# Forget-gate projection with high and low weights packed in one stationary block, and first-pair Q/K high parts written by the scalar engine

A Trainium2 kernel in raw Bass, reviewed for correctness before it was run.

## The reference

~~~python
import jax, jax.numpy as jnp
from jax import lax
import numpy as np
D_MODEL = 1024
BATCH = 1
SEQ = 512
DEPTH = 1
HEAD_DIM = 64
N_HEADS_SB = 8
N_HEADS_FOX = 8
D_SB = N_HEADS_SB * HEAD_DIM
D_FOX = N_HEADS_FOX * HEAD_DIM
D_FF = 2816
CONV_WIDTH = 3
Q_BLOCK = 128
LN_EPS = 1e-5
DEEPNORM_ALPHA = (2.0 * DEPTH) ** 0.25
DEEPNORM_BETA = (8.0 * DEPTH) ** -0.25
FORGET_BIAS_MEAN = 3.0
SPLIT_SIZES = (D_SB, D_SB, D_SB, D_FOX, D_FOX, D_FOX, N_HEADS_FOX, D_MODEL, D_MODEL)
SPLIT_POINTS = tuple(int(v) for v in np.cumsum(SPLIT_SIZES)[:-1])
N_IN = int(sum(SPLIT_SIZES))
kernel_name = 'hybrid_stickbreak_fox_convglu_deepnorm'
def layer_norm(x, g, b):
    xf = x.astype(jnp.float32)
    mean = jnp.mean(xf, axis=-1, keepdims=True)
    var = jnp.mean(jnp.square(xf - mean), axis=-1, keepdims=True)
    y = (xf - mean) * lax.rsqrt(var + LN_EPS)
    return (y * g.astype(jnp.float32) + b.astype(jnp.float32)).astype(x.dtype)
def split_heads(t, n_heads):
    b, s, _ = t.shape
    return t.reshape(b, s, n_heads, HEAD_DIM).transpose(0, 2, 1, 3)
def merge_heads(t):
    b, h, s, d = t.shape
    return t.transpose(0, 2, 1, 3).reshape(b, s, h * d)
def stick_breaking_attention(q, k, v):
    seq = q.shape[2]
    scale = HEAD_DIM ** -0.5
    outs = []
    for i in range(seq // Q_BLOCK):
        end = (i + 1) * Q_BLOCK
        qb = q[:, :, i * Q_BLOCK:end]
        kb, vb = k[:, :, :end], v[:, :, :end]
        z = jnp.einsum('bhqd,bhkd->bhqk', qb, kb).astype(jnp.float32) * scale
        q_pos = jnp.arange(i * Q_BLOCK, end)
        k_pos = jnp.arange(end)
        strict = k_pos[None, :] < q_pos[:, None]
        log_beta = jax.nn.log_sigmoid(z)
        log_one_minus = jnp.where(strict, jax.nn.log_sigmoid(-z), 0.0)
        suffix = lax.cumsum(log_one_minus, axis=3, reverse=True) - log_one_minus
        weights = jnp.where(strict, jnp.exp(log_beta + suffix), 0.0)
        outs.append(jnp.einsum('bhqk,bhkd->bhqd', weights.astype(vb.dtype), vb))
    return jnp.concatenate(outs, axis=2)
def forgetting_attention(q, k, v, cum_log_f):
    seq = q.shape[2]
    scale = HEAD_DIM ** -0.5
    outs = []
    for i in range(seq // Q_BLOCK):
        end = (i + 1) * Q_BLOCK
        qb = q[:, :, i * Q_BLOCK:end]
        kb, vb = k[:, :, :end], v[:, :, :end]
        c_q = cum_log_f[:, :, i * Q_BLOCK:end]
        c_k = cum_log_f[:, :, :end]
        z = jnp.einsum('bhqd,bhkd->bhqk', qb, kb).astype(jnp.float32) * scale
        z = z + c_q[..., :, None] - c_k[..., None, :]
        q_pos = jnp.arange(i * Q_BLOCK, end)
        k_pos = jnp.arange(end)
        causal = k_pos[None, :] <= q_pos[:, None]
        p = jax.nn.softmax(jnp.where(causal, z, -jnp.inf), axis=-1)
        outs.append(jnp.einsum('bhqk,bhkd->bhqd', p.astype(vb.dtype), vb))
    return jnp.concatenate(outs, axis=2)
def causal_depthwise_conv(u, w_conv, b_conv):
    seq = u.shape[1]
    u_pad = jnp.pad(u, ((0, 0), (CONV_WIDTH - 1, 0), (0, 0)))
    y = b_conv
    for tap in range(CONV_WIDTH):
        y = y + w_conv[tap] * u_pad[:, tap:tap + seq]
    return y
def setup_inputs(seed: int = 0) -> dict:
    key = jax.random.key(seed)
    ks = jax.random.split(key, 16)
    f32 = jnp.float32
    x = jax.random.normal(ks[0], (BATCH, SEQ, D_MODEL), f32)
    col_scale = np.ones((N_IN,), np.float32)
    bounds = (0,) + SPLIT_POINTS + (N_IN,)
    for idx in (2, 5):
        col_scale[bounds[idx]:bounds[idx + 1]] = DEEPNORM_BETA
    bias_offset = np.zeros((N_IN,), np.float32)
    bias_offset[bounds[6]:bounds[7]] = FORGET_BIAS_MEAN
    w_in = jax.random.normal(ks[1], (DEPTH, D_MODEL, N_IN), f32) * D_MODEL ** -0.5 * jnp.asarray(col_scale)
    b_in = 0.02 * jax.random.normal(ks[2], (DEPTH, N_IN), f32) + jnp.asarray(bias_offset)
    w_proj_sb = jax.random.normal(ks[3], (DEPTH, D_SB, D_MODEL), f32) * D_SB ** -0.5 * DEEPNORM_BETA
    w_proj_fox = jax.random.normal(ks[4], (DEPTH, D_FOX, D_MODEL), f32) * D_FOX ** -0.5 * DEEPNORM_BETA
    w_out = jax.random.normal(ks[5], (DEPTH, D_MODEL, D_MODEL), f32) * D_MODEL ** -0.5 * DEEPNORM_BETA
    ln1_g = 1.0 + 0.02 * jax.random.normal(ks[6], (DEPTH, D_MODEL), f32)
    ln1_b = 0.02 * jax.random.normal(ks[7], (DEPTH, D_MODEL), f32)
    w_up = jax.random.normal(ks[8], (DEPTH, D_MODEL, 2 * D_FF), f32) * D_MODEL ** -0.5
    w_conv = jax.random.normal(ks[9], (DEPTH, CONV_WIDTH, D_FF), f32) * CONV_WIDTH ** -0.5
    b_conv = 0.02 * jax.random.normal(ks[10], (DEPTH, D_FF), f32)
    w_down = jax.random.normal(ks[11], (DEPTH, D_FF, D_MODEL), f32) * D_FF ** -0.5 * DEEPNORM_BETA
    ln2_g = 1.0 + 0.02 * jax.random.normal(ks[12], (DEPTH, D_MODEL), f32)
    ln2_b = 0.02 * jax.random.normal(ks[13], (DEPTH, D_MODEL), f32)
    return {'x': x, 'w_in': w_in, 'b_in': b_in, 'w_proj_sb': w_proj_sb,
            'w_proj_fox': w_proj_fox, 'w_out': w_out, 'ln1_g': ln1_g, 'ln1_b': ln1_b,
            'w_up': w_up, 'w_conv': w_conv, 'b_conv': b_conv, 'w_down': w_down,
            'ln2_g': ln2_g, 'ln2_b': ln2_b}
def reference(x, w_in, b_in, w_proj_sb, w_proj_fox, w_out, ln1_g, ln1_b,
              w_up, w_conv, b_conv, w_down, ln2_g, ln2_b):
    for l in range(DEPTH):
        h = jnp.einsum('bsd,dn->bsn', x, w_in[l]) + b_in[l]
        q_sb, k_sb, v_sb, q_fx, k_fx, v_fx, f_logit, g_sb, g_fx = jnp.split(h, SPLIT_POINTS, axis=-1)
        o_sb = stick_breaking_attention(split_heads(q_sb, N_HEADS_SB),
                                        split_heads(k_sb, N_HEADS_SB),
                                        split_heads(v_sb, N_HEADS_SB))
        cum_log_f = lax.cumsum(jax.nn.log_sigmoid(f_logit.astype(jnp.float32)), axis=1)
        o_fx = forgetting_attention(split_heads(q_fx, N_HEADS_FOX),
                                    split_heads(k_fx, N_HEADS_FOX),
                                    split_heads(v_fx, N_HEADS_FOX),
                                    cum_log_f.transpose(0, 2, 1))
        y_sb = jnp.einsum('bse,ed->bsd', merge_heads(o_sb), w_proj_sb[l])
        y_fx = jnp.einsum('bse,ed->bsd', merge_heads(o_fx), w_proj_fox[l])
        merged = jax.nn.sigmoid(g_sb) * y_sb + jax.nn.sigmoid(g_fx) * y_fx
        mix = jnp.einsum('bsd,de->bse', merged, w_out[l])
        x = layer_norm(DEEPNORM_ALPHA * x + mix, ln1_g[l], ln1_b[l])
        u = jnp.einsum('bsd,df->bsf', x, w_up[l])
        u_gate, u_val = jnp.split(u, 2, axis=-1)
        a = jax.nn.gelu(causal_depthwise_conv(u_gate, w_conv[l], b_conv[l]), approximate=False) * u_val
        ffn = jnp.einsum('bsf,fd->bsd', a, w_down[l])
        x = layer_norm(DEEPNORM_ALPHA * x + ffn, ln2_g[l], ln2_b[l])
    return x
_drawn_inputs = setup_inputs
def setup_inputs(seed=0):
    import zlib
    import numpy as np
    out = dict(_drawn_inputs(seed))
    spreads = {}
    factors = {'ln1_b': 2.741, 'b_conv': 8.0, 'ln2_g': 2.892, 'ln2_b': 2.747}
    for name, (base, spread) in spreads.items():
        noise = np.random.default_rng([zlib.crc32(name.encode()), seed]).standard_normal(out[name].shape)
        drawn = base * np.exp(spread * noise) if base else spread * noise
        out[name] = __import__('jax').numpy.asarray(drawn.astype(out[name].dtype))
    for name, factor in factors.items():
        out[name] = (out[name] * factor).astype(out[name].dtype)
    return out
~~~

## The kernel before

This version passed the check below.

Parts that the change does not touch are left out, as marked.

~~~python
import concourse.bass as bass
from concourse import mybir
from contextlib import ExitStack
P = 128
D_MODEL = 1024
SEQ = 512
HEAD_DIM = 64
D_SB = 512
D_FOX = 512
N_FORGET = 8
D_FF = 2816
CONV_WIDTH = 3
LN_EPS = 1e-5
ALPHA = 2.0 ** 0.25
KB = D_MODEL // P
SB = SEQ // P
FB = D_FF // P
PAIRS = D_SB // P
HALVES = 2 * PAIRS
NG = 2 * KB
BIG = 1e30
N_F = KB
N_QK0 = N_F + 1
N_PAIR = N_QK0 + 4
# ... lines 25 to 37 left out
FILLS = fills_of_halves()
FIRST = [N_PAIR + sum(map(len, FILLS[:h])) for h in range(HALVES + 1)]
TAIL = HALVES - 1
# ... lines 41 to 54 left out
FILL_BANKS, MIXED_BANKS = banks_of_halves()
QK_BLOCK = {(h // 2 + 1, index): FIRST[h] + k for h in range(HALVES) for k, (kind, index) in enumerate(FILLS[h])
            if kind == "qk"}
N_MERGE = FIRST[HALVES]
N_UP = N_MERGE + KB
N_DOWN = N_UP + 2 * FB
N_BLOCKS = N_DOWN + FB
W_SLOTS = 4
RESIDENT = 5
COL_QK = 0
COL_G = COL_QK + 4 * PAIRS
COL_F = COL_G + NG
COL_CW = COL_F + 1
COL_CB = COL_CW + CONV_WIDTH * FB
COL_SEL = COL_CB + FB
COL_MASK = COL_SEL + 6
N_COLS = COL_MASK + N_FORGET
KEY_OFF = [0, 640, 1024, 512]
QUERY_OFF = [896, 1024, 512, 0]
FLAT = 1280
MASKED = ([(768, 2)], [(384, 1), (1152, 1)])
def layer(nc, xT, x_tok, w_stream, w_out, cols, rows, square, out):
    f32, f32r, bf16 = mybir.dt.float32, mybir.dt.float32r, mybir.dt.bfloat16
    ACT, ALU, AX = mybir.ActivationFunctionType, mybir.AluOpType, mybir.AxisListType
    ds = bass.ds
    K = 1024
# ... lines 81 to 97 left out
    a_lo = at("a_lo", [P, W_SLOTS + 1, SEQ], f32r, area_x + 10 * K)
    oT_hi = at("oT_hi", [P, KB, SEQ], f32r, area_o)
    oT_lo = at("oT_lo", [P, KB, SEQ], f32r, area_o + 16 * K)
    x1T_hi = at("x1T_hi", [P, KB, SEQ], f32r, area_o)
    x1T_lo = at("x1T_lo", [P, KB, SEQ], f32r, area_o + 16 * K)
    xT_raw = at("xT_raw", [P, KB, SEQ], f32, area_g)
    f_e = at("f_e", [P, SEQ], f32, area_g + 16 * K)
    f_min = at("f_min", [P, SEQ], f32, area_g + 18 * K)
    f_log = at("f_log", [P, SEQ], f32, area_g + 20 * K)
    f_zero = at("f_zero", [P, SEQ], f32, area_g + 22 * K)
    f_cum = at("f_cum", [P, SEQ], f32, area_g)
    f_hi = at("f_hi", [P, SEQ], f32r, area_g + 2 * K)
    f_lo = at("f_lo", [P, SEQ], f32r, area_g + 28 * K)
    f_tmp = at("f_tmp", [P, SEQ], f32, area_g + 30 * K)
    g_all = at("g_all", [P, NG, SEQ], f32, area_g)
    x1 = at("x1", [P, SB, D_MODEL], f32, area_g)
    ln_rows = at("ln_rows", [P, 4, D_MODEL], f32, area_g + 16 * K)
    v_all = at("v_all", [P, SB, 1024], f32, area_a)
    sb_ql = [at("sb_ql0", [P, SEQ], f32r, area_a + 22 * K), at("sb_ql1", [P, SEQ], f32r, area_g + 24 * K)]
    k_lo = at("k_lo", [P, SEQ], f32r, area_a + 24 * K)
    sb_q = [at("sb_q0", [P, SEQ], f32r, area_a + 16 * K), at("sb_q1", [P, SEQ], f32r, area_a + 18 * K)]
    sb_k = [at("sb_k0", [P, SEQ], f32r, area_a + 20 * K), at("sb_k1", [P, SEQ], f32r, area_a + 26 * K)]
    fx_q = [at("fx_q0", [P, SEQ], f32r, area_c + 5952), at("fx_q1", [P, SEQ], f32r, area_g + 28 * K)]
    fx_k = [at("fx_k0", [P, SEQ], f32r, area_c + 5952 + 2 * K), at("fx_k1", [P, SEQ], f32r, area_g + 30 * K)]
    q_bias_rows = at("q_bias_rows", [P, 2, SEQ], f32r, area_a + 66 * K)
    k_bias_rows = at("k_bias_rows", [P, 2, SEQ], f32r, area_a + 28 * K)
# ... lines 124 to 164 left out
    assert COL_MASK + N_FORGET == N_COLS and 4 * N_COLS <= 576
    def plain(ap):
        return ap.bitcast(f32)
    with ExitStack() as ctx:
        ps = ctx.enter_context(nc.psum_tensor("ps", [P, 8 * 512], f32))
        def bank(i):
            return ps[:, 512 * i:512 * (i + 1)]
        SB_PS, FX_PS = 0, 3 * 512
        def sem(name):
            return ctx.enter_context(nc.semaphore(name))
# ... lines 175 to 179 left out
        wout_in = [sem(f"wout_in{k}") for k in range(KB)]
        last_in = [sem(f"last_in{k}") for k in range(RESIDENT)]
        tok_in = [sem(f"tok_in{s}") for s in range(SB)]
        stored = sem("stored")
        first_hi, warm_set = sem("first_hi"), sem("warm_set")
        hi_ready, lo_ready = sem("hi_ready"), sem("lo_ready")
        wout_hi_done, wout_split = sem("wout_hi_done"), sem("wout_split")
        block_done = sem("block_done")
        xhi_ready, xlo_ready = sem("xhi_ready"), sem("xlo_ready")
        const_ready = sem("const_ready")
        v_summed = sem("v_summed")
        v_ready = sem("v_ready")
        f_absed, f_exped, f_lned = sem("f_absed"), sem("f_exped"), sem("f_lned")
        f_mined, f_logged, f_cumed = sem("f_mined"), sem("f_logged"), sem("f_cumed")
        f_split, f_lo_done, f_part, f_ready = sem("f_split"), sem("f_lo_done"), sem("f_part"), sem("f_ready")
        block_read = sem("block_read")
        qk_hi_done, qk_split = sem("qk_hi_done"), sem("qk_split")
        v_hi_done, v_split = sem("v_hi_done"), sem("v_split")
        sel_ready = sem("sel_ready")
        sb_scored, sb_turned, sb_mixed = sem("sb_scored"), sem("sb_turned"), sem("sb_mixed")
        sb_masked = sem("sb_masked")
        sb_absed, sb_relued, sb_exped, sb_lned = sem("sb_absed"), sem("sb_relued"), sem("sb_exped"), sem("sb_lned")
        sb_summed, sb_logged, sb_weighed = sem("sb_summed"), sem("sb_logged"), sem("sb_weighed")
        sb_w_hi, sb_w_split = sem("sb_w_hi"), sem("sb_w_split")
        fx_scored, fx_turned, fx_mixed = sem("fx_scored"), sem("fx_turned"), sem("fx_mixed")
# ... lines 205 to 217 left out
        x1_turned, x1_hi_done, x1_split = sem("x1_turned"), sem("x1_hi_done"), sem("x1_split")
        cv_biased, cv_one, cv_done, gelu_done = sem("cv_biased"), sem("cv_one"), sem("cv_done"), sem("gelu_done")
        act_ready, a_hi_done, a_split = sem("act_ready"), sem("a_hi_done"), sem("a_split")
        STACK = 4 * 16
        N_RESIDENT = N_BLOCKS - RESIDENT
        FREE_MERGE = 4
        FREE_ACT = 2
        block = ctx.enter_context(nc.Block())
        def rows_of(e):
            return slice(HEAD_DIM * e, HEAD_DIM * (e + 1))
        def other_rows(e):
            return rows_of(1 - e)
        def v_of_pair(pair, b):
            return v_all[:, :, ds(pair * P + D_SB * b, P)].rearrange("p s (e d) -> p s e d", e=2)
        def a_slot(f):
            return f % W_SLOTS if f < FB - 1 else W_SLOTS
        @block.sync
        def _(sp):
            def load(n, slot):
                sp.dma_start(w_raw[:, slot, :], w_stream[ds(n, 1), :, :].rearrange("o p c -> p (o c)")
                             if not isinstance(n, int) else w_stream[n, :, :]).then_inc(raw_in[slot], 16)
            def load_x(k):
                sp.dma_start(xT_raw[:, k, :], xT[k, :, :]).then_inc(x_in[k], 16)
            sp.dma_start(xT_raw[:, 0, :], xT[0, :, :]).then_inc(x_in[0], 16)
            sp.dma_start(w_raw[:, 0, 0:512], w_stream[0, :, 0:512]).then_inc(first_in, 16)
            sp.dma_start(w_raw[:, 0, 512:1024], w_stream[0, :, 512:1024]).then_inc(raw_in[0], 16)
            for k in range(1, W_SLOTS):
                load_x(k)
                load(k, k)
            for k in range(W_SLOTS, KB):
                load_x(k)
            sp.dma_start(col[:], cols).then_inc(const_in, 16)
            sp.dma_start(ident[:], square[:, 0, :]).then_inc(const_in, 16)
            sp.dma_start(sq_raw[:], square).then_inc(const_in, 16)
# ... lines 252 to 254 left out
            def load_when_free(n):
                sp.wait_ge(block_done, n - (W_SLOTS - 1))
                load(n, n % W_SLOTS)
            def stack(b):
                for e in range(2):
                    own, other = rows_of(e), other_rows(e)
                    q, k = (sb_q[e], sb_k[e]) if b == 0 else (fx_q[e], fx_k[e])
                    k_other = k_lo[own, :] if b == 0 else k_bias_rows[own, e, :]
                    sp.dma_start(plain(q[other, :]), plain(q[own, :])).then_inc(stack_in[b], 16)
                    sp.dma_start(plain(k[other, :]), plain(k_other)).then_inc(stack_in[b], 16)
            for n in range(W_SLOTS, N_PAIR + 3):
                load_when_free(n)
# ... lines 267 to 269 left out
            for h in range(HALVES):
                pair = (h + 1) // 2
                for k in range(len(FILLS[h])):
                    load_when_free(FIRST[h] + 3 + k)
                    if h % 2 == 0 and k == 0:
                        sp.wait_ge(qk_split, pair * 4 + 4)
                        stack(1)
                    if h % 2 == 1 and h < TAIL and k == 2:
                        sp.wait_ge(qk_split, pair * 4 + 2)
                        stack(0)
            load_when_free(N_MERGE + 3)
# ... lines 281 to 295 left out
            with sp.Fori(0, n_loop) as i:
                for j in range(4):
                    sp.wait_ge(block_done, 4 * i + (N_UP + 1 + j))
                    load(4 * i + (N_UP + 4 + j), (N_UP + j) % 4)
            for n in range(N_UP + 4 + 4 * n_loop, N_DOWN + 4):
                load_when_free(n)
            for r in range(2, 4):
                load_row(r)
            sp.wait_ge(block_done, N_DOWN)
            for k in range(RESIDENT):
                sp.dma_start(r_raw[:, k, :], w_stream[N_RESIDENT + k, :, :]).then_inc(last_in[k], 16)
            n_loop = (N_RESIDENT - N_DOWN - 4) // 4
            with sp.Fori(0, n_loop) as i:
                for j in range(4):
                    sp.wait_ge(block_done, 4 * i + (N_DOWN + 1 + j))
                    load(4 * i + (N_DOWN + 4 + j), (N_DOWN + j) % 4)
            for n in range(N_DOWN + 4 + 4 * n_loop, N_RESIDENT):
# ... lines 313 to 320 left out
        def _(pool):
            def low(n, slot):
                pool.wait_ge(hi_ready, n + 1)
                for half_ in range(2):
                    cs = slice(512 * half_, 512 * (half_ + 1))
                    lo = nc.gpsimd.tensor_tensor(w_lo[:, slot, cs], w_raw[:, slot, cs], plain(w_hi[:, slot, cs]),
                                                 ALU.subtract)
                lo.then_inc(lo_ready, 1)
            def v_low(pair):
                for b in range(2):
                    pool.wait_ge(v_hi_done, pair * 2 + (b + 1))
                    nc.gpsimd.tensor_tensor(v_parts[:, b, :, :, 1, :], v_of_pair(pair, b),
                                            plain(v_parts[:, b, :, :, 0, :]), ALU.subtract).then_inc(v_split, 1)
            assert (N_PAIR + 3) % 4 == 0
            pool.wait_ge(first_hi, 1)
            with pool.Fori(0, (N_PAIR + 3) // 4) as i:
                for j in range(4):
                    low(4 * i + j, j)
            pool.wait_ge(v_ready, 2 * SB)
            for h in range(HALVES):
                for n in range(FIRST[h] + 3, FIRST[h + 1] + 3):
                    if n <= N_MERGE:
                        low(n, n % 4)
                    if h % 2 == 0 and n == FIRST[h] + 3:
                        v_low(h // 2)
            low(N_MERGE + 1, (N_MERGE + 1) % 4)
            with pool.Fori(0, 2) as i:
                for j in range(4):
                    d = 4 * i + j
                    low(4 * i + (N_MERGE + 2 + j), (N_MERGE + 2 + j) % 4)
                    pool.wait_ge(wout_hi_done, d + 1)
                    row_block = (slice(None), ds(d, 1))
                    nc.gpsimd.tensor_tensor(wout_lo[row_block].rearrange("p o c -> p (o c)"),
                                            wout_raw[row_block].rearrange("p o c -> p (o c)"),
                                            plain(wout_hi[row_block].rearrange("p o c -> p (o c)")),
                                            ALU.subtract).then_inc(wout_split, 1)
            n_loop = (N_RESIDENT - N_UP - 2) // 4
            with pool.Fori(0, n_loop) as i:
# ... lines 359 to 362 left out
            for k in range(RESIDENT):
                pool.wait_ge(hi_ready, N_RESIDENT + k + 1)
                nc.gpsimd.tensor_tensor(r_lo[:, k, :], r_raw[:, k, :], plain(r_hi[:, k, :]),
                                        ALU.subtract).then_inc(lo_ready, 1)
        @block.scalar
        def _(act):
            def table(index):
                act.add_instruction(mybir.InstLoadActFuncSet(
                    name=nc.get_next_instruction_name(), act_func_set_id=index,
                    engine=mybir.EngineType.Activation))
            def arrived(n, slot, turn):
                act.wait_ge(raw_in[slot], turn * 16 + 16)
            def high(n, slot, turn, used):
                arrived(n, slot, turn)
                if used is not None:
                    act.wait_ge(block_done, used)
                nc.scalar.activation(w_hi[:, slot, :], w_raw[:, slot, :], ACT.Copy).then_inc(hi_ready, 1)
            def high_in_order(n):
                high(n, n % 4, n // 4, n - 3 if n >= 4 else None)
            table(SET_LN_EXP)
            for k in range(KB):
                act.wait_ge(x_in[k], 16)
                nc.scalar.activation(xT_hi[:, k, :], xT_raw[:, k, :], ACT.Copy).then_inc(xhi_ready, 1)
                if k > 0:
                    high_in_order(k)
                    continue
                arrived(0, 0, 0)
                nc.scalar.activation(w_hi[:, 0, 512:1024], w_raw[:, 0, 512:1024], ACT.Copy).then_inc(hi_ready, 1)
            for n in range(N_F, N_F + 3):
                high_in_order(n)
            high_in_order(N_F + 3)
            act.wait_ge(block_done, N_F + 1)
            act.wait_ge(const_in, 48)
            nc.scalar.activation(f_e[:], bank(0), ACT.Abs, bias=col[:, COL_F:COL_F + 1]).then_inc(f_absed, 1)
            act.wait_ge(f_absed, 1)
            nc.scalar.activation(f_e[:], f_e[:], ACT.Exp, scale=-1.0).then_inc(f_exped, 1)
            act.wait_ge(f_exped, 1)
            nc.scalar.activation(f_e[:], f_e[:], ACT.Ln, bias=1.0).then_inc(f_lned, 1)
            def read_qk(pair, j, bank_, done, free):
                act.wait_ge(block_done, done)
                if free is not None:
                    act.wait_ge(qk_split, free)
                bias = (q_bias if j % 2 == 0 else col)[:, ds(pair * 4 + j, 1)]
                nc.scalar.activation(qk_t[:, j % 2, :], bank(bank_), ACT.Identity, bias=bias,
                                     scale=HEAD_DIM ** -0.5 if j % 2 == 0 else 1.0).then_inc(block_read, 1)
            act.wait_ge(const_ready, 1)
            for j in range(4):
                if j < 3:
                    high_in_order(N_QK0 + j + 3)
                read_qk(0, j, 6 + j % 2, N_QK0 + j + 1, j - 1 if j >= 2 else None)
            high_in_order(N_PAIR + 2)
            def read_fill(h, k):
                kind, index = FILLS[h][k]
                if kind == "gate":
                    act.wait_ge(block_done, FIRST[h] + k + 1)
                    nc.scalar.activation(g_all[:, index, :], bank(FILL_BANKS[h][k]), ACT.Identity,
                                         bias=col[:, COL_G + index:COL_G + index + 1]).then_inc(block_read, 1)
                else:
                    pair = h // 2 + 1
# ... lines 422 to 426 left out
            def half(h):
# ... lines 428 to 433 left out
                else:
                    act.wait_ge(sb_masked, 2 * h)
                nc.scalar.activation(sb_t[:], scores, ACT.Abs).then_inc(sb_absed, 1)
                nc.scalar.activation(sb_r[:], scores, ACT.Relu).then_inc(sb_relued, 1)
                act.wait_ge(sb_absed, h + 1)
                nc.scalar.activation(sb_t[:], sb_t[:], ACT.Exp, scale=-1.0).then_inc(sb_exped, 1)
                act.wait_ge(sb_exped, h + 1)
                nc.scalar.activation(sb_t[:], sb_t[:], ACT.Ln, bias=1.0).then_inc(sb_lned, 1)
                if h == 0:
                    read_fill(h, 0)
# ... lines 444 to 453 left out
                if e == 0:
                    if h > 0:
                        act.wait_ge(fx_mixed, h)
                    for b in range(2):
                        nc.scalar.activation(v_parts[:, b, :, :, 0, :], v_of_pair(pair, b),
                                             ACT.Copy).then_inc(v_hi_done, 1)
                act.wait_ge(sb_logged, h + 1)
                nc.scalar.activation(sb_t[:], sb_t[:], ACT.Exp).then_inc(sb_weighed, 1)
                act.wait_ge(fx_turned, h + 1)
                nc.scalar.activation(fx_hi[:], ps[:, FX_PS:FX_PS + FLAT], ACT.Copy).then_inc(fx_w_hi, 1)
                fill(h, 1)
                if len(FILLS[h]) == 4 and h != TAIL:
                    fill(h, 2)
                act.wait_ge(sb_turned, h + 1)
                nc.scalar.activation(sb_hi[:], scores, ACT.Copy).then_inc(sb_w_hi, 1)
                last = 3 if len(FILLS[h]) == 4 and h != TAIL else 2
                read_fill(h, last)
                for b, mixed in ((1, fx_mixed), (0, sb_mixed)):
# ... lines 472 to 475 left out
                    nc.scalar.activation(o_low[b][HEAD_DIM * e:HEAD_DIM * (e + 1), :],
                                         ps[HEAD_DIM:P, place:place + 512], ACT.Copy).then_inc(o_low_done[b], 1)
                high_in_order(FIRST[h] + last + 3)
                if h == TAIL:
# ... lines 480 to 486 left out
            def merged_high(d):
                act.wait_ge(mg_sum, d + 1)
                nc.scalar.activation(mT_hi[:, d, :], bank(MERGE_BANKS[d % 4] + 1), ACT.Copy).then_inc(mg_hi, 1)
            for d in range(KB):
                for b in range(2):
# ... lines 492 to 517 left out
            def a_high(f, slot):
                act.wait_ge(act_ready, f + (FREE_ACT + 1))
                if not isinstance(f, int) or W_SLOTS <= f < FB - 1:
                    act.wait_ge(block_done, f + (N_DOWN - W_SLOTS + 1))
                nc.scalar.activation(a_hi[:, slot, :], aT[:, ds(f, 1), :].rearrange("p o c -> p (o c)"),
                                     ACT.Copy).then_inc(a_hi_done, 1)
            def up_pair(i):
                for j in range(2):
                    f = 2 * i + j
                    for g in range(2):
                        m = N_UP + 2 * j + g + 3
                        high(None, m % 4, i + m // 4, 4 * i + (m - 3))
                    act.wait_ge(block_done, 4 * i + (N_UP + 2 * j + 1))
                    act.wait_ge(act_ready, f + 1)
                    nc.scalar.activation(conv[:, j, :], bank(2 * j), ACT.Identity,
# ... lines 533 to 553 left out
            for k in range(RESIDENT):
                act.wait_ge(last_in[k], 16)
                nc.scalar.activation(r_hi[:, k, :], r_raw[:, k, :], ACT.Copy).then_inc(hi_ready, 1)
            for f in range(4 + 4 * n_loop, FB):
                a_high(f, a_slot(f))
# ... lines 559 to 561 left out
        def _(dve):
            def split_lo(out_lo, whole, part_hi):
                return nc.vector.tensor_tensor(out_lo, whole, plain(part_hi), ALU.subtract)
            nc.vector.memset(warm[:], 0.0).then_inc(warm_set, 1)
            dve.wait_ge(first_in, 16)
            nc.vector.tensor_copy(w_hi[:, 0, 0:512], w_raw[:, 0, 0:512]).then_inc(first_hi, 1)
            for k in range(KB):
                dve.wait_ge(xhi_ready, k + 1)
                split_lo(xT_lo[:, k, :], xT_raw[:, k, :], xT_hi[:, k, :]).then_inc(xlo_ready, 1)
            dve.wait_ge(const_in, 48)
            nc.vector.tensor_scalar(q_bias[:], col[:, COL_QK:COL_QK + 4 * PAIRS], HEAD_DIM ** -0.5, None,
# ... lines 573 to 580 left out
            for e in range(2):
                nc.vector.memset(plain(sb_ql[e][other_rows(e), :]), 0.0)
            nc.vector.memset(f_zero[:], 0.0).then_inc(const_ready, 1)
            dve.wait_ge(vb_in, 16)
            for i, b in enumerate(V_READ):
                s, br = b // 2, b % 2
                if i < 2 * SB - 1:
                    dve.wait_ge(v_summed, i + 1)
                else:
                    dve.wait_ge(block_done, KB)
                nc.vector.tensor_tensor(v_all[:, s, 512 * br:512 * (br + 1)], bank(b),
                                        vb_row[:, 512 * br:512 * (br + 1)], ALU.add).then_inc(v_ready, 1)
            dve.wait_ge(block_done, N_F + 1)
            dve.wait_ge(f_absed, 1)
            nc.vector.tensor_scalar(f_min[:], bank(0), col[:, COL_F:COL_F + 1], 0.0, ALU.add,
                                    ALU.min).then_inc(f_mined, 1)
            dve.wait_ge(f_mined, 1)
            dve.wait_ge(f_lned, 1)
            nc.vector.tensor_tensor(f_log[:], f_min[:], f_e[:], ALU.subtract).then_inc(f_logged, 1)
            dve.wait_ge(f_logged, 1)
            nc.vector.tensor_tensor_scan(f_cum[:], f_log[:], f_zero[:], 0.0, ALU.add, ALU.add).then_inc(f_cumed, 1)
            dve.wait_ge(f_cumed, 1)
            nc.vector.tensor_copy(f_hi[:], f_cum[:]).then_inc(f_split, 1)
            dve.wait_ge(f_split, 1)
            split_lo(f_lo[:], f_cum[:], f_hi[:]).then_inc(f_lo_done, 1)
            dve.wait_ge(f_lo_done, 1)
            def forget_rows(k, c0, sides):
                nc.vector.tensor_scalar(f_tmp[:], plain(f_lo[:]), col[:, c0 + 1:c0 + 2], col[:, c0 + 2:c0 + 3],
                                        ALU.mult, ALU.add).then_inc(f_part, 1)
                dve.wait_ge(f_part, k + 1)
                for side, r in sides:
                    nc.vector.scalar_tensor_tensor(side, plain(f_hi[r, :]), col[r, c0:c0 + 1], f_tmp[r, :],
                                                   ALU.mult, ALU.add).then_inc(f_ready, 1)
            def select_bias(h, e):
                other = other_rows(e)
                nc.vector.tensor_scalar(q_bias_rows[other, e, :], f_lhs[other, :], col[other, ds(COL_MASK + h, 1)],
                                        None, ALU.mult).then_inc(sel_ready, 1)
            def split_qk(j, m, read):
                dve.wait_ge(block_read, read)
                whole = qk_t[:, j % 2, :]
                halves = [(rows_of(e), e) for e in range(2)]
                hi = [(sb_q, sb_k, fx_q)[j][e][r, :] if j < 3 else k_bias_rows[r, e, :] for r, e in halves]
                for r, e in halves:
                    last = nc.vector.tensor_copy(hi[e], whole[r, :])
                last.then_inc(qk_hi_done, 1)
                dve.wait_ge(qk_hi_done, m + 1)
                for r, e in halves:
                    lo = (sb_ql[e][r, :], k_lo[r, :], q_bias_rows[r, e, :], fx_k[e][r, :])[j]
                    last = split_lo(lo, whole[r, :], hi[e])
                last.then_inc(qk_split, 1)
            split_qk(0, 0, 1)
            forget_rows(0, COL_SEL, [(k_bias_rows[other_rows(e), e, :], other_rows(e)) for e in range(2)])
            split_qk(1, 1, 2)
            dve.wait_ge(f_ready, 2)
            forget_rows(1, COL_SEL + 3, [(f_lhs[:], slice(0, P))])
            dve.wait_ge(f_ready, 3)
            select_bias(0, 0)
            for j in range(2, 4):
                split_qk(j, j, j + 1)
            def split_next(h, j):
                pair = h // 2 + 1
                if h % 2 == 0 or pair == PAIRS:
                    return
                if j < 2:
                    dve.wait_ge(sb_scored, h + 1)
# ... lines 646 to 658 left out
            def sb_sums(h, rs=range(SB)):
                dve.wait_ge(sb_relued, h + 1)
                dve.wait_ge(sb_lned, h + 1)
                for r in rs:
                    keys = slice(QUERY_OFF[r], QUERY_OFF[r] + P * (r + 1))
                    nc.vector.tensor_tensor_scan(sb_t[:, keys][:, ::-1], sb_t[:, keys][:, ::-1], sb_r[:, keys][:, ::-1],
                                                 0.0, ALU.add, ALU.add).then_inc(sb_summed, 1)
            def mask_sb(h):
                dve.wait_ge(sb_scored, h + 1)
                for first, step in ((768, 128), (384, 768)):
                    blocks = ps[:, SB_PS + first:SB_PS + first + 2 * step].rearrange("p (a c) -> p a c", a=2)[:, :, 0:P]
                    nc.vector.tensor_tensor(blocks, blocks, sb_mask[:], ALU.add).then_inc(sb_masked, 1)
            def half(h):
                pair, e = h // 2, h % 2
# ... lines 673 to 689 left out
                nc.vector.tensor_tensor(sb_t[:], ps[:, SB_PS:SB_PS + FLAT], sb_t[:],
                                        ALU.subtract).then_inc(sb_logged, 1)
                if h < HALVES - 1:
                    select_bias(h + 1, 1 - e)
                split_next(h, 0)
                dve.wait_ge(fx_w_hi, h + 1)
                split_lo(fx_lo[:], ps[:, FX_PS:FX_PS + FLAT], fx_hi[:]).then_inc(fx_w_split, 1)
                split_next(h, 1)
                split_next(h, 2)
                dve.wait_ge(sb_w_hi, h + 1)
                split_lo(sb_lo[:], ps[:, SB_PS:SB_PS + FLAT], sb_hi[:]).then_inc(sb_w_split, 1)
                split_next(h, 3)
                rows_ = slice(HEAD_DIM * e, HEAD_DIM * (e + 1))
                for b in (1, 0):
# ... lines 704 to 706 left out
                    nc.vector.tensor_tensor(o_sum[b][rows_, :], ps[0:HEAD_DIM, place:place + 512],
                                            o_low[b][rows_, :], ALU.add).then_inc(o_added[b], 1)
                    dve.wait_ge(o_added[b], h + 1)
                    nc.vector.tensor_copy(o_hi, o_sum[b][rows_, :]).then_inc(o_hi_done[b], 1)
# ... lines 711 to 785 left out
            def up_pair(i):
                for j in range(2):
                    f = 2 * i + j
                    for t, (before, after) in ((1, (cv_biased, cv_one)), (2, (cv_one, cv_done))):
                        dve.wait_ge(before, f + 1)
                        nc.vector.scalar_tensor_tensor(
                            conv[:, j, t:SEQ], ps[:, 512 * 2 * j:512 * (2 * j + 1) - t],
                            col[:, ds(f * CONV_WIDTH + (COL_CW + CONV_WIDTH - 1 - t), 1)], conv[:, j, t:SEQ],
                            ALU.mult, ALU.add).then_inc(after, 1)
                    dve.wait_ge(gelu_done, f + 1)
                    dve.wait_ge(block_done, 4 * i + (N_UP + 2 * j + 2))
                    nc.vector.tensor_tensor(aT[:, ds(f, 1), :].rearrange("p o c -> p (o c)"), bank(2 * j + 1),
                                            gelu[:, j, :], ALU.mult).then_inc(act_ready, 1)
# ... lines 799 to 818 left out
        def _(pe):
            def product(out_, lhs, rhs, start=False, stop=False):
                return nc.tensor.matmul(out_, lhs, rhs, start=start, stop=stop, skip_group_check=True)
            def split_product(out_, l_hi, l_lo, r_hi, r_lo, start, stop):
                product(out_, l_hi, r_hi, start=start)
                product(out_, l_hi, r_lo)
                return product(out_, l_lo, r_hi, stop=stop)
            def weight_ready(n):
                pe.wait_ge(lo_ready, n + 1)
            def column_block(n, slot, bank_, ks=range(KB)):
                weight_ready(n)
                for k in ks:
# ... lines 831 to 833 left out
                if KB - 1 in ks:
                    last.then_inc(block_done, 1)
            def v_product(b, k, x_part, w_part, start=False, stop=False):
                s, br = b // 2, b % 2
# ... lines 838 to 842 left out
            for k in range(KB - 1):
                for turn_, (ready_x, x_part, ready_w, w_part) in enumerate((
# ... lines 845 to 851 left out
                    for b in (0, 2, 4, 6, 1, 3, 5, 7):
                        if k == 0 and turn_ == 0 and b == 1:
                            pe.wait_ge(hi_ready, 1)
                        last = v_product(b, k, x_part, w_part, start=k == 0 and turn_ == 0)
                last.then_inc(block_done, 1)
            pe.wait_ge(xlo_ready, KB)
            weight_ready(KB - 1)
            for b in V_READ:
                v_product(b, KB - 1, xT_hi, w_hi)
                v_product(b, KB - 1, xT_lo, w_hi)
                last = v_product(b, KB - 1, xT_hi, w_lo, stop=True)
                last.then_inc(v_summed if b != V_READ[-1] else block_done, 1)
            pe.wait_ge(v_ready, 1)
            column_block(N_F, N_F % 4, 0)
            for j in range(4):
                if j < 2:
                    pe.wait_ge(v_ready, 2 + j)
                else:
                    pe.wait_ge(block_read, j - 1)
                column_block(N_QK0 + j, (N_QK0 + j) % 4, 6 + j % 2)
            def masked(places):
                for o, n_blocks in places:
                    mask = mask_bf[:, 0:n_blocks, :].rearrange("p s c -> p (s c)")
                    last = product(ps[:, SB_PS + o:SB_PS + o + P * n_blocks], ident_bf[:], mask)
                return last
            def half(h):
# ... lines 878 to 880 left out
                def fill(place):
                    at_, end = sum(shares[:place]), sum(shares[:place + 1])
                    while at_ < end:
# ... lines 884 to 886 left out
                        if row == 0 and k < 2:
                            pe.wait_ge(block_read, read_before - 1 + k)
                            if h > 0:
                                pe.wait_ge(o_added[1 - k], h)
                        elif row == 0:
                            pe.wait_ge(block_read, read_before + k - 1)
                        column_block(FIRST[h] + k, (FIRST[h] + k) % 4, bank_, rows_)
                        at_ += len(rows_)
                def turned(base, weights):
                    for r in range(SB):
                        for c in range(r + 1):
                            o = base + KEY_OFF[c] + P * (r - c)
                            last = nc.tensor.transpose(
                                ps[:, o:o + P], weights[:, QUERY_OFF[r] + P * c:QUERY_OFF[r] + P * (c + 1)], ident[:])
                    return last
                fill(0)
                pe.wait_ge(qk_split, pair * 4 + 2)
                if h == 0:
                    pe.wait_ge(v_ready, 2 * SB)
                    pe.wait_ge(f_mined, 1)
                    pe.wait_ge(f_absed, 1)
                else:
                    pe.wait_ge(sb_w_split, h)
                pe.wait_ge(stack_in[0], (pair + 1) * STACK)
                for q, k, first in ((sb_q[e][:], sb_k[e][:], True), (sb_ql[e][:], sb_k[e][:], False)):
                    for r in (3, 2, 1, 0):
                        o, width = SB_PS + QUERY_OFF[r], P * (r + 1)
                        last = product(ps[:, o:o + width], q[:, P * r:P * (r + 1)], k[:, 0:width], start=first and r > 0)
                    if h == 0:
                        last = masked(MASKED[0 if first else 1])
                last.then_inc(sb_scored, 1)
                fill(1)
                pe.wait_ge(qk_split, pair * 4 + 4)
                if h > 0:
                    pe.wait_ge(fx_w_split, h)
                pe.wait_ge(sel_ready, h + 1)
                pe.wait_ge(stack_in[1], (pair + 1) * STACK)
                for q, k, first in ((q_bias_rows[:, e, :], k_bias_rows[:, e, :], True), (fx_q[e][:], fx_k[e][:], False)):
                    for r in (3, 2, 1, 0):
# ... lines 926 to 934 left out
                fill(4)
                pe.wait_ge(v_split, pair * 2 + 2)
                for b, split, hi, lo, mixed in ((1, fx_w_split, fx_hi, fx_lo, fx_mixed),
                                                (0, sb_w_split, sb_hi, sb_lo, sb_mixed)):
                    place = 512 * MIXED_BANKS[h][b]
                    pe.wait_ge(split, h + 1)
                    pe.wait_ge(block_read, read_before + placed - 1 + (1 - b))
                    for r in range(SB):
                        v = v_parts[:, b, r, e, :, :].rearrange("p t d -> p (t d)")
# ... lines 944 to 952 left out
            with pe.Fori(0, 2) as i:
                for j in range(4):
                    weight_ready(4 * i + (N_MERGE + j))
                    pe.wait_ge(merged, 4 * i + (j + 1))
                    if j == 1:
                        pe.wait_ge(block_read, N_MERGE - N_QK0)
                    for k in (0, 1, 2, 4, 5, 6, 3, 7):
                        if j == 0 and k % PAIRS == PAIRS - 1:
                            pe.wait_ge(o_split[k // PAIRS], HALVES)
                        w = (slice(None), (N_MERGE + j) % 4, slice(P * k, P * (k + 1)))
                        last = split_product(bank(MERGE_BANKS[j] + k // PAIRS), w_hi[w], w_lo[w], oT_hi[:, k, :],
                                             oT_lo[:, k, :], k % PAIRS == 0, k % PAIRS == PAIRS - 1)
                    last.then_inc(block_done, 1)
            def turn(s):
                for half_ in range(2):
# ... lines 968 to 1052 left out
V_READ = (0, 6, 7, 1, 2, 3, 4, 5)
MERGE_BANKS = (0, 2, 4, 6)
DOWN_BANKS = ((4, 5), (6, 7), (0, 1), (2, 3))
SET_SIGMOID, SET_LN_EXP, SET_GELU = 2, 6, 10
def kernel(x, w_in, b_in, w_proj_sb, w_proj_fox, w_out, ln1_g, ln1_b, w_up, w_conv, b_conv, w_down, ln2_g, ln2_b):
# ... lines 1058 to 1103 left out
    args = [nc.dram_tensor(name, value.shape, mybir.dt.from_np(value.dtype), kind="ExternalInput").ap()
            for name, value in arrays.items()]
    out = nc.dram_tensor("out_dram", (SEQ, D_MODEL), mybir.dt.float32, kind="ExternalOutput").ap()
# ... lines 1107 to 1110 left out
~~~

## The change

The forget-gate block holds its columns twice, so the change puts rounded weights in the first 64 columns and their remainders in the last 64. Two matmuls per contraction block then replace three, and a half-swap followed by an add combines the two halves of the result. For the first head pair, ScalarE writes the rounded Q/K parts straight from PSUM, which removes the copies from VectorE's startup chain. The forget scratch tiles move so that the earlier Q/K writes do not meet them.

~~~diff
--- before.py
+++ after.py
@@ -106,10 +106,12 @@
     f_log = at("f_log", [P, SEQ], f32, area_g + 20 * K)
     f_zero = at("f_zero", [P, SEQ], f32, area_g + 22 * K)
     f_cum = at("f_cum", [P, SEQ], f32, area_g)
     f_hi = at("f_hi", [P, SEQ], f32r, area_g + 2 * K)
-    f_lo = at("f_lo", [P, SEQ], f32r, area_g + 28 * K)
-    f_tmp = at("f_tmp", [P, SEQ], f32, area_g + 30 * K)
+    f_lo = at("f_lo", [P, SEQ], f32r, area_g + 8 * K)
+    f_swap = at("f_swap", [P, SEQ], f32, area_g + 4 * K)
+    f_sum = at("f_sum", [P, SEQ], f32, area_g + 6 * K)
+    f_tmp = at("f_tmp", [P, SEQ], f32, area_g + 10 * K)
     g_all = at("g_all", [P, NG, SEQ], f32, area_g)
     x1 = at("x1", [P, SB, D_MODEL], f32, area_g)
     ln_rows = at("ln_rows", [P, 4, D_MODEL], f32, area_g + 16 * K)
     v_all = at("v_all", [P, SB, 1024], f32, area_a)
@@ -188,8 +190,9 @@
         xhi_ready, xlo_ready = sem("xhi_ready"), sem("xlo_ready")
         const_ready = sem("const_ready")
         v_summed = sem("v_summed")
         v_ready = sem("v_ready")
+        f_swapped, f_summed = sem("f_swapped"), sem("f_summed")
         f_absed, f_exped, f_lned = sem("f_absed"), sem("f_exped"), sem("f_lned")
         f_mined, f_logged, f_cumed = sem("f_mined"), sem("f_logged"), sem("f_cumed")
         f_split, f_lo_done, f_part, f_ready = sem("f_split"), sem("f_lo_done"), sem("f_part"), sem("f_ready")
         block_read = sem("block_read")
@@ -226,8 +229,13 @@
         def rows_of(e):
             return slice(HEAD_DIM * e, HEAD_DIM * (e + 1))
         def other_rows(e):
             return rows_of(1 - e)
+        def high_of(j, e):
+            r = rows_of(e)
+            return (sb_q, sb_k, fx_q)[j][e][r, :] if j < 3 else k_bias_rows[r, e, :]
+        def f_columns(tile, half_):
+            return tile[:, N_F % 4, :].rearrange("p (k c) -> p k c", c=P)[:, :, HEAD_DIM * half_:HEAD_DIM * (half_ + 1)]
         def v_of_pair(pair, b):
             return v_all[:, :, ds(pair * P + D_SB * b, P)].rearrange("p s (e d) -> p s e d", e=2)
         def a_slot(f):
             return f % W_SLOTS if f < FB - 1 else W_SLOTS
@@ -332,11 +340,16 @@
                     nc.gpsimd.tensor_tensor(v_parts[:, b, :, :, 1, :], v_of_pair(pair, b),
                                             plain(v_parts[:, b, :, :, 0, :]), ALU.subtract).then_inc(v_split, 1)
             assert (N_PAIR + 3) % 4 == 0
             pool.wait_ge(first_hi, 1)
-            with pool.Fori(0, (N_PAIR + 3) // 4) as i:
+            with pool.Fori(0, N_F // 4) as i:
                 for j in range(4):
                     low(4 * i + j, j)
+            pool.wait_ge(hi_ready, N_F + 1)
+            nc.gpsimd.tensor_tensor(f_columns(w_hi, 1), f_columns(w_raw, 1), plain(f_columns(w_hi, 0)),
+                                    ALU.subtract).then_inc(lo_ready, 1)
+            for n in range(N_F + 1, N_PAIR + 3):
+                low(n, n % 4)
             pool.wait_ge(v_ready, 2 * SB)
             for h in range(HALVES):
                 for n in range(FIRST[h] + 3, FIRST[h + 1] + 3):
                     if n <= N_MERGE:
@@ -387,25 +400,36 @@
                     high_in_order(k)
                     continue
                 arrived(0, 0, 0)
                 nc.scalar.activation(w_hi[:, 0, 512:1024], w_raw[:, 0, 512:1024], ACT.Copy).then_inc(hi_ready, 1)
-            for n in range(N_F, N_F + 3):
+            arrived(N_F, N_F % 4, N_F // 4)
+            act.wait_ge(block_done, N_F - 3)
+            nc.scalar.activation(f_columns(w_hi, 0), f_columns(w_raw, 0), ACT.Copy).then_inc(hi_ready, 1)
+            for n in range(N_F + 1, N_F + 4):
                 high_in_order(n)
-            high_in_order(N_F + 3)
             act.wait_ge(block_done, N_F + 1)
+            for e in range(2):
+                nc.scalar.activation(f_swap[rows_of(e), :], ps[other_rows(e), 0:SEQ], ACT.Copy).then_inc(f_swapped, 1)
             act.wait_ge(const_in, 48)
-            nc.scalar.activation(f_e[:], bank(0), ACT.Abs, bias=col[:, COL_F:COL_F + 1]).then_inc(f_absed, 1)
+            act.wait_ge(f_summed, 1)
+            nc.scalar.activation(f_e[:], f_sum[:], ACT.Abs, bias=col[:, COL_F:COL_F + 1]).then_inc(f_absed, 1)
             act.wait_ge(f_absed, 1)
             nc.scalar.activation(f_e[:], f_e[:], ACT.Exp, scale=-1.0).then_inc(f_exped, 1)
             act.wait_ge(f_exped, 1)
             nc.scalar.activation(f_e[:], f_e[:], ACT.Ln, bias=1.0).then_inc(f_lned, 1)
             def read_qk(pair, j, bank_, done, free):
                 act.wait_ge(block_done, done)
                 if free is not None:
                     act.wait_ge(qk_split, free)
-                bias = (q_bias if j % 2 == 0 else col)[:, ds(pair * 4 + j, 1)]
-                nc.scalar.activation(qk_t[:, j % 2, :], bank(bank_), ACT.Identity, bias=bias,
-                                     scale=HEAD_DIM ** -0.5 if j % 2 == 0 else 1.0).then_inc(block_read, 1)
+                biases, scale = (q_bias, HEAD_DIM ** -0.5) if j % 2 == 0 else (col, 1.0)
+                read = nc.scalar.activation(qk_t[:, j % 2, :], bank(bank_), ACT.Identity,
+                                            bias=biases[:, ds(pair * 4 + j, 1)], scale=scale)
+                if pair == 0:
+                    for e in range(2):
+                        r = rows_of(e)
+                        read = nc.scalar.activation(high_of(j, e), bank(bank_)[r, :], ACT.Identity,
+                                                    bias=biases[r, ds(j, 1)], scale=scale)
+                read.then_inc(block_read, 1)
             act.wait_ge(const_ready, 1)
             for j in range(4):
                 if j < 3:
                     high_in_order(N_QK0 + j + 3)
@@ -589,11 +613,12 @@
                 else:
                     dve.wait_ge(block_done, KB)
                 nc.vector.tensor_tensor(v_all[:, s, 512 * br:512 * (br + 1)], bank(b),
                                         vb_row[:, 512 * br:512 * (br + 1)], ALU.add).then_inc(v_ready, 1)
-            dve.wait_ge(block_done, N_F + 1)
-            dve.wait_ge(f_absed, 1)
-            nc.vector.tensor_scalar(f_min[:], bank(0), col[:, COL_F:COL_F + 1], 0.0, ALU.add,
+            dve.wait_ge(f_swapped, 2)
+            nc.vector.tensor_tensor(f_sum[:], bank(0), f_swap[:], ALU.add).then_inc(f_summed, 1)
+            dve.wait_ge(f_summed, 1)
+            nc.vector.tensor_scalar(f_min[:], f_sum[:], col[:, COL_F:COL_F + 1], 0.0, ALU.add,
                                     ALU.min).then_inc(f_mined, 1)
             dve.wait_ge(f_mined, 1)
             dve.wait_ge(f_lned, 1)
             nc.vector.tensor_tensor(f_log[:], f_min[:], f_e[:], ALU.subtract).then_inc(f_logged, 1)
@@ -618,20 +643,21 @@
             def split_qk(j, m, read):
                 dve.wait_ge(block_read, read)
                 whole = qk_t[:, j % 2, :]
                 halves = [(rows_of(e), e) for e in range(2)]
-                hi = [(sb_q, sb_k, fx_q)[j][e][r, :] if j < 3 else k_bias_rows[r, e, :] for r, e in halves]
-                for r, e in halves:
-                    last = nc.vector.tensor_copy(hi[e], whole[r, :])
-                last.then_inc(qk_hi_done, 1)
-                dve.wait_ge(qk_hi_done, m + 1)
+                hi = [high_of(j, e) for e in range(2)]
+                if m >= 4:
+                    for r, e in halves:
+                        last = nc.vector.tensor_copy(hi[e], whole[r, :])
+                    last.then_inc(qk_hi_done, 1)
+                    dve.wait_ge(qk_hi_done, m - 3)
                 for r, e in halves:
                     lo = (sb_ql[e][r, :], k_lo[r, :], q_bias_rows[r, e, :], fx_k[e][r, :])[j]
                     last = split_lo(lo, whole[r, :], hi[e])
                 last.then_inc(qk_split, 1)
             split_qk(0, 0, 1)
+            split_qk(1, 1, 2)
             forget_rows(0, COL_SEL, [(k_bias_rows[other_rows(e), e, :], other_rows(e)) for e in range(2)])
-            split_qk(1, 1, 2)
             dve.wait_ge(f_ready, 2)
             forget_rows(1, COL_SEL + 3, [(f_lhs[:], slice(0, P))])
             dve.wait_ge(f_ready, 3)
             select_bias(0, 0)
@@ -861,9 +887,14 @@
                 v_product(b, KB - 1, xT_lo, w_hi)
                 last = v_product(b, KB - 1, xT_hi, w_lo, stop=True)
                 last.then_inc(v_summed if b != V_READ[-1] else block_done, 1)
             pe.wait_ge(v_ready, 1)
-            column_block(N_F, N_F % 4, 0)
+            weight_ready(N_F)
+            for k in range(KB):
+                w = w_hi[:, N_F % 4, P * k:P * (k + 1)]
+                product(bank(0), w, xT_hi[:, k, :], start=k == 0)
+                last = product(bank(0), w, xT_lo[:, k, :], stop=k == KB - 1)
+            last.then_inc(block_done, 1)
             for j in range(4):
                 if j < 2:
                     pe.wait_ge(v_ready, 2 + j)
                 else:
@@ -902,10 +933,9 @@
                 fill(0)
                 pe.wait_ge(qk_split, pair * 4 + 2)
                 if h == 0:
                     pe.wait_ge(v_ready, 2 * SB)
-                    pe.wait_ge(f_mined, 1)
-                    pe.wait_ge(f_absed, 1)
+                    pe.wait_ge(f_summed, 1)
                 else:
                     pe.wait_ge(sb_w_split, h)
                 pe.wait_ge(stack_in[0], (pair + 1) * STACK)
                 for q, k, first in ((sb_q[e][:], sb_k[e][:], True), (sb_ql[e][:], sb_k[e][:], False)):
~~~

## The check

The check is the build for the chip, then a run in the instruction-level simulator with its race detector on. The run must end, and the outputs must be finite and agree with the reference within bounds. The ways it can end:

A. it passes
B. a data race: two accesses to the same memory (SBUF, PSUM or DRAM) that nothing orders, a PSUM bank conflict among them
C. a semaphore race: a wait that different increments can meet, or an increment or clear that is not ordered with a wait and can change what the wait sees
D. deadlock or hang: instructions wait on each other for ever, whether the build finds the cycle, the simulator stops, or the run times out
E. NaN or inf turns up in an output or on the way
F. wrong values: finite, but they differ from the reference by more than the check allows
G. a read of memory that was never written or still holds another tile's data, or an access out of bounds
H. the build refuses the kernel: no space, an operand or instruction that the hardware rules do not allow, or a check of the builder such as low-precision accumulation
I. the chip stops the program with an error

## The review, before the run

**Packed weights, slot 0 (N_F = 8).**
- ScalarE waits for `raw_in[0]` >= 48, which is the loads of blocks 0, 4 and 8. It then waits for `block_done` >= 5, so PE has finished block 4, and writes half 0.
- Pool waits for `hi_ready` >= 9, writes half 1 and raises `lo_ready` to 9. PE's `weight_ready(N_F)` therefore covers both writers.
- Pool's counts still run 0..7, then 8, then 9..15, as the old four-trip loop did.
- Block 12 reloads and rewrites slot 0 only after `block_done` >= 9. Both halves of `w_hi` are written before PE reads them.

**Bank 0.**
- PE starts after `v_ready` >= 1. ScalarE makes two swap copies after `block_done` >= 9.
- VectorE reads bank 0 only after `f_swapped` >= 2, so the two engines never read the bank together. The Trainium skill's PSUM page counts even two simultaneous reads as a collision.
- PE rewrites the bank in half 0 after `f_summed` >= 1, which follows both ScalarE copies and the VectorE read. Dropping the `f_absed` and `f_mined` waits is sound, since those instructions now read `f_sum` in SBUF.

**Scratch tiles.**
- `f_swap`, `f_sum`, `f_lo` and `f_tmp` lie over `xT_raw` blocks 2 to 5. PE waited for `xlo_ready` = 8 before `block_done` reached 9, so every reader of `xT_raw` is finished.
- The same bytes become `g_all` indices 2 to 5. Of the tiles shown, those live until late sit at indices 12, 14 and 15, which fits gates filled in ascending order; the list itself is not shown.
- Gate 0 overlies `f_cum`, whose last read precedes `split_qk(0, 0, 1)`. Later gates in half 0 follow `fx_turned`, hence `sel_ready` and `forget_rows(1, ...)`.
- Leaving 28K and 30K is necessary, because ScalarE now writes `fx_q1` there while `forget_rows` may still run.

**Direct high parts.**
- `block_read` is raised by the last of three ScalarE instructions, so PE cannot reuse bank 6 or 7 early and VectorE's `split_lo` sees finished high parts.
- ScalarE has waited for `f_summed` before any of these writes, so VectorE's value-bias adds and constant setup are complete. That closes hazards with earlier VectorE users of that memory.
- `qk_t` reuse at j = 2 and 3 still waits for `qk_split` 1 and 2.
- ScalarE writes the own rows of `k_bias_rows` while `forget_rows(0, ...)` writes the other rows. The partitions are disjoint.
- `qk_hi_done` now starts at m = 4. The wait `m - 3` gives 1, 2, and so on, matching the increments.

**Reordering on VectorE.**
- `qk_split` = 2 no longer implies that `forget_rows(0, ...)` has run. Its consumer, the FoX score, waits for `qk_split` >= 4 and `sel_ready`, both of which come later. `stack(0)` reads only stick-breaking tiles.
- `f_ready` still reaches 2, then 3.

**Cycles.** ScalarE waits for `f_summed`, and VectorE for `f_swapped` and the value sums. PE needs only `v_ready` >= 1 and weights already requested for block 8. No loop closes.

**Legality.**
- VectorE takes one PSUM input in the `f_sum` add.
- The shift from partition 64 to 0 matches the existing `o_low` copies at e = 0.
- Pool touches only SBUF, and its output is f32r, as `w_lo` was.

**Numerics.**
- Rows 0..63 hold `w_hi·(x_hi + x_lo)` and rows 64..127 hold `w_lo·(x_hi + x_lo)`. Their sum also includes the low-by-low term that was dropped before.
- ScalarE's f32 and f32r outputs come from the same affine, so the remainder stays consistent.

**Least trusted place.** `f_columns(w_raw, 1)` minus `f_columns(w_hi, 0)` is a remainder only if the host repeats the forget columns with a period dividing 64. The packing code is not shown.

The head masks use opposite halves for even and odd heads. An eight-column mask over both halves, with selectors common to the two, points to a repeated layout. A different layout would give finite wrong values.

Chances: A 88%, B 3%, C 1%, D 1%, E 0.5%, F 4.5%, G 1%, H 0.8%, I 0.2%.

Forecast: A

## The result

The version passed the check. It also gave the right result on a Trainium2 chip.

## Which parts matter

Each of these was run through the same check:

- the change without its part at lines 336 to 396 (from `with pool.Fori(0, (N_PAIR + 3) // 4) as i:`) of the kernel before: deadlocked ("DeadlockException: Deadlock detected! / simulate(): machine quiescent with 12 timeline(s) still parked — deadlock: /   core 0 I-1554: parked on SemWait { wait: SyncWait { sync_type: semaphore, id: 149, ant_name: Some("f_swapped"), wait_mode: sem_ge_imm, wait_value: Some(2), wait_reg: None }, receive_overhead_ns: 7 }")
- the change without its part at lines 405 to 595 (from `bias = (q_bias if j % 2 == 0 else col)[:, ds(pair * 4 + j, 1)]`) of the kernel before: deadlocked ("DeadlockException: Deadlock detected! / simulate(): machine quiescent with 17 timeline(s) still parked — deadlock: /   core 0 I-1573: parked on SemWait { wait: SyncWait { sync_type: semaphore, id: 151, ant_name: Some("f_absed"), wait_mode: sem_ge_imm, wait_value: Some(1), wait_reg: None }, receive_overhead_ns: 7 }")
- the change without its part at lines 865 to 907 (from `column_block(N_F, N_F % 4, 0)`) of the kernel before: read memory that it had not written, or went out of bounds ("RuntimeError: Attempt to read data for sbuf tensor w_lo_50 (id: 7) accessed memory that's potentially conflicting with /   - w_raw_49 (line 86, ")

## Why

The version passed the check and gave the right result on a Trainium2 chip. Three runs with a part removed show which pieces depend on each other.

**Packed weight block.** ScalarE writes `f_columns(w_hi, 0)` and raises `hi_ready` to 9. Pool waits `pool.wait_ge(hi_ready, N_F + 1)`, writes `f_columns(w_hi, 1)` and raises `lo_ready` to 9. PE's `weight_ready(N_F)` waits for that 9, so one count covers both writers.

Block 8 no longer writes `w_lo` at all. With the PE part removed, `column_block(N_F, N_F % 4, 0)` returned. The run failed with "Attempt to read data for sbuf tensor w_lo_50 (id: 7) accessed memory that's potentially conflicting with /   - w_raw_49". That fits `w_lo` sharing bytes with `w_raw`, so that slot 0 held raw weights of block 8. The declarations are left out and the message is cut short, so the sharing is inferred.

**Bank 0.** ScalarE makes two copies of opposite halves, each raising `f_swapped` by 1. VectorE waits `dve.wait_ge(f_swapped, 2)` before `nc.vector.tensor_tensor(f_sum[:], bank(0), f_swap[:], ALU.add)`. This orders the `f_swap` writes and keeps the two engines out of the bank at the same time. A wait for 1 would leave the second copy unordered against the add (not run).

With the Pool and ScalarE part removed, nothing raised `f_swapped`. VectorE stood at its wait for 2 with no increment left in the program. The tool names that semaphore and that value.

**The f_summed handover.** With the `read_qk` and VectorE part removed, ScalarE's code still had `act.wait_ge(f_summed, 1)` ahead of the Abs that raises `f_absed`. Further down, VectorE's code again had `dve.wait_ge(f_absed, 1)`. VectorE waited for ScalarE, and ScalarE waited for an increment that had been removed with VectorE's add. The tool reports a wait on `f_absed` at 1. In the whole change, VectorE raises `f_summed` before anything needs `f_absed`, so the chain runs one way.

**Reuse of bank 0 by PE.** Half 0 waits `pe.wait_ge(f_summed, 1)`. The add follows both ScalarE copies, and the later Abs and minimum read `f_sum` in SBUF. One wait therefore replaces the two old ones.

**Direct high parts.** `read.then_inc(block_read, 1)` sits on the last of three ScalarE reads. An increment on the first would release the bank and VectorE's `split_lo` early (not run). ScalarE writes the high part of `fx_q1` at `area_g + 28 * K` once `qk_split` reaches 1. VectorE may then still be reading `f_lo` in `forget_rows`. Had `f_lo` stayed at 28 K, the two would be unordered (not run).

**Counts.** `qk_hi_done` is first raised at m = 4, and `m - 3` waits for 1 there. Keeping `m + 1` would ask for 5 after one increment and hang (not run).

**Numbers.** Rows 0 to 63 of bank 0 hold the high-weight product and rows 64 to 127 the low-weight product. The swap and add give each row their sum.

**Not settled.** The host packing of the forget columns is left out. The correct outputs fit a layout that repeats every 64 columns, or within them, but the code shown does not prove it. The gate order within `FILLS`, on which reuse of `area_g` rests, is also left out. No run isolates the scratch tile moves or the VectorE reordering.

## On a chip

For this version the question was answered by a run: it gave the right result on a Trainium2 chip. The check counts a PSUM bank conflict among its data races, and the pass means that none was reported; the Trainium skill's PSUM page says colliding readers mostly get wrong data, and here the `f_swapped` wait keeps ScalarE and VectorE apart. Nothing shown says how many chip runs were made.

## The review in hindsight

The forecast was right. The deciding step was to follow `hi_ready` and `lo_ready` to 9 through both writers of the packed block, then `f_swapped` to 2 and `f_summed` to 1 across ScalarE, VectorE and PE. Two of the runs broke on `f_swapped` and on the `f_summed` chain, which the review had traced.

There is one real flaw. The review says "Leaving 28K and 30K is necessary, because ScalarE now writes `fx_q1` there". Each of these tiles takes 2 K per partition, so `fx_q1` covers 28 K to 30 K only. At 30 K lies `fx_k1`, and `high_of` never returns it: for j = 3 it gives `k_bias_rows`. The low part of `fx_k1` is still written by VectorE in its own later `split_qk`. ScalarE's new write therefore explains the move of `f_lo`, but not that of `f_tmp`.

The review also did not note that block 8 stops writing `w_lo`, so that PE must stop reading it. The run without the PE part showed that dependency. The version as written satisfies it.

## What to carry to other kernels

When a change moves one operand into another tile, check every reader of the old tile; here, restoring the old three-product block failed on a `w_lo` slot that was no longer filled. When a step is handed from one engine to another, count the new semaphore on all engines together: with either side's part missing, a wait was left with no increment. When a second engine starts to read a PSUM bank, check that waits keep its reads and the first engine's apart, since the Trainium skill's PSUM page counts even simultaneous reads by two engines in the same bank and quadrant as a collision.
